# A change to a kernel

A Trainium2 kernel in raw Bass. Each change is traced through the code before it is run; then its result is given, and at the end why.

## The inputs

From the reference program:

~~~python
D_MODEL = 1024
BATCH = 1
SEQ = 512
DEPTH = 1
ATT_PATTERNS = ((128, 1), (512, 4), (2048, 16))
ATT_GROUPS = len(ATT_PATTERNS)
ATT_HEADS = 8
ATT_HEAD_DIM = 64
ATT_WIDTH = ATT_HEADS * ATT_HEAD_DIM
ATT_BLOCK = 128
RWKV_WIDTH = D_MODEL
RWKV_HEAD_DIM = 64
RWKV_HEADS = RWKV_WIDTH // RWKV_HEAD_DIM
DECAY_LORA = 64
AAA_LORA = 64
GATE_LORA = 160
D_FF = 2816
CONV_WIDTH = 3
N_BRANCHES = 2
ATT_IN = ATT_GROUPS * 3 * ATT_WIDTH
RWKV_IN = 3 * RWKV_WIDTH + DECAY_LORA + AAA_LORA + GATE_LORA
GATE_IN = N_BRANCHES * D_MODEL
N_IN = ATT_IN + RWKV_IN + GATE_IN
RMS_EPS = 1e-6
GN_EPS = 64e-5
CHUNK = 64
Q_BLOCK = 128
MLA_HEADS = 8
MLA_NOPE = 64
MLA_ROPE = 32
MLA_QK = MLA_NOPE + MLA_ROPE
MLA_V = 64
Q_LORA = 256
KV_LORA = 128
ROPE_BASE = 10000.0
CA_HEADS = 8
CA_HEAD_DIM = 64
LEFT_CHUNKS = 8
BAND = (LEFT_CHUNKS + 1) * CHUNK
MAX_REL = 256
MLA_WIDTH = MLA_HEADS * MLA_V
CA_WIDTH = CA_HEADS * CA_HEAD_DIM
N_GROUPS = 4
EXPERTS_PER_GROUP = 8
TOP_K = 2
EXPERT_FF = 256
def setup_inputs(seed=0):
    out = dict(first_inputs(seed))
    for name, value in second_inputs(seed + 1).items():
        if name != "x":
            out[name + "_2"] = value
    return out
def setup_inputs(seed=0):
    import zlib
    import numpy as np
    out = dict(_drawn_inputs(seed))
    spreads = {}
    factors = {'norm1_w': 2.967,
     'b_gate': 4.536,
     'w2': 7.34,
     'a0': 4.233,
     'k_k': 4.53,
     'k_a': 3.9,
     'lnx_w': 4.505,
     'lnx_b': 7.19,
     'conv_b': 3.769,
     'g_mix_2': 4.79,
     'g_q_2': 8.0,
     'g_kv_2': 8.0,
     'b_rg_2': 18.691,
     'b_re_2': 17.972,
     'g_final_2': 7.793,
     'g_ffn_2': 5.404}
    for name, (base, spread) in spreads.items():
        noise = np.random.default_rng([zlib.crc32(name.encode()), seed]).standard_normal(out[name].shape)
        drawn = base * np.exp(spread * noise) if base else spread * noise
        out[name] = __import__('jax').numpy.asarray(drawn.astype(out[name].dtype))
    for name, factor in factors.items():
        out[name] = (out[name] * factor).astype(out[name].dtype)
    return out
~~~

## The kernel

This version passes the check below. Parts that the changes do not touch are left out, as marked.

~~~python
from contextlib import ExitStack
import numpy as np
import concourse.bass as bass
from concourse import mybir
F32 = mybir.dt.float32
F32R = mybir.dt.float32r
I32 = mybir.dt.int32
ACT = mybir.ActivationFunctionType
ALU = mybir.AluOpType
AX = mybir.AxisListType
P = 128
T = 512
D = 1024
KT = D // P
R = 4
SLOT = 2048
# ... lines 17 to 23 left out
SLOTS = 64
# ... lines 25 to 34 left out
def shape_constants():
    p = np.arange(P)[:, None]
    parts = []
    at = {}
    def add(name, a):
        at[name] = (sum(x.shape[1] for x in parts), a.shape[1])
        parts.append(np.ascontiguousarray(a, dtype=np.float32))
    add("ident", (p == np.arange(P)[None, :]))
# ... lines 43 to 65 left out
    add("slots", np.broadcast_to(np.arange(SLOTS)[None, :], (P, SLOTS)))
    add("rows", np.broadcast_to(SLOTS * np.arange(32)[None, :], (P, 32)))
    return np.concatenate(parts, axis=1), at
CONSTS, CONST_AT = shape_constants()
NCONST = CONSTS.shape[1]
PHASES = [("ada1", 8), ("lora", 2), ("rkv", 12), ("rw_out", 8), ("qk", 12), ("v", 6), ("at_gate", 4), ("at_out", 4), ("w_o", 4),
          ("up", 22), ("down", 12), ("in2", 9), ("lat2", 14), ("mla_out", 8), ("band_out", 8),
          ("w_out2", 4), ("moe", 96)]
FIRST, _n = {}, 0
for _name, _k in PHASES:
    FIRST[_name] = _n
    _n += _k
STREAMED = (1, 0, 2)
# ... lines 79 to 91 left out
def emptied(quad, product, sub, engine):
    i = PNAMES.index(product)
    n = 2 * sum(engine in who for _, who in PRODUCTS[:i])
    if engine in PRODUCTS[i][1]:
# ... lines 96 to 98 left out
    return quad * PER_QUAD[engine] + n
class Link:
    def __init__(self, eng, sem):
        self.eng, self.sem, self.n, self.off = eng, sem, 0, 0
# ... lines 103 to 108 left out
def build(nc, a, stop=99):
    with ExitStack() as ctx:
# ... lines 111 to 114 left out
        def sem(name):
            return ctx.enter_context(nc.semaphore(name))
        ring = sb("ring", [P, R, SLOT])
# ... lines 118 to 123 left out
        ps = ctx.enter_context(nc.psum_tensor("ps", [P, 8, 512], F32))
        def area(at, *dims):
            n = int(np.prod(dims))
            v = arena[:, at:at + n]
            if len(dims) == 1:
                return v
            if len(dims) == 2:
                return v.rearrange("p (a b) -> p a b", b=dims[1])
            return v.rearrange("p (a b c) -> p a b c", b=dims[1], c=dims[2])
# ... lines 133 to 137 left out
        ident, ones, headones, eye64 = cst("ident"), cst("ones"), cst("headones"), cst("eye64")
        ACC = area(36608, 5, 256)
        ADA_TILE = [area(at, 4, 256) for at in (32512, 33536)]
# ... lines 141 to 160 left out
        def rounded(name, at, *shape):
            return nc.alloc_sbuf_tensor_at(name, [P, *shape], F32R, offset=at)
        H_HIGH = rounded("h_high", offset_of["arena"] + 19456 * 4, KT, T)
        H1_HIGH = rounded("h1_high", offset_of["arena"] + 24320 * 4, KT, T)
        W1_HIGH = rounded("w1_high", offset_of["arena"] + 20224 * 4, 2, SLOT)
        H_LOW = rounded("h_low", offset_of["hT"], KT, T)
        W_HIGH = rounded("w_high", offset_of["arena"] + 23552 * 4, 2, SLOT)
# ... lines 168 to 170 left out
        W_LOW = rounded("w_low", offset_of["ring"], R, SLOT)
# ... lines 172 to 174 left out
        VA = area(14848, 4, T)
        QB, KB, VB = area(16896, 4, T), area(18944, 4, T), area(20992, 4, T)
        BT = area(23040, 8, T)
        CH = area(27136, T)
        COS, SIN = area(27648, T), area(28160, T)
        PROB2 = [[area(28672 + (2 * i + e) * T, T) for e in range(2)] for i in range(2)]
        PROBT2 = [[area(at, T) for at in (30720, 35328)], [area(at, T) for at in (35840, 36352)]]
        DIAG, ONORM = area(37376, 2, P), area(37632, P)
        OA, OB = area(31232, 4, T), area(33280, 4, T)
        LSQ, LRT = area(35328, 3, T), area(36864, 2, T)
        ROT = area(35328, 2, T)
        ANG = area(31232, 4, T)
        BROW = area(33280, 640)
        merged2, gate2 = area(6656, KT, T), area(4096, 2, T)
        H2T = area(4096, 4, D)
        XE = area(8192, 2, 8, 2 * SLOTS)
        PICKED = area(10240, 2, 4, 2 * SLOTS)
        SG, MH, MHT = area(11264, 256), area(11520, 256), area(11776, 2, 2 * SLOTS)
        YO = area(12288, 2, D)
        WR, BRT = area(12288, KT, 36), area(12576, 36)
        RL = area(12672, 4, 36)
        rt_ = [area(12832 + 160 * i, 160) for i in range(12)]
        C2S = small[:, 88:96]
        mod2 = small[:, 96:144]
        rt_e = area(14880, 20)
        MCON = area(14912, 224)
        BEF, SLOT_NO, ROWS = MCON[:, 0:128], MCON[:, 128:192], MCON[:, 192:224]
        SEL, F1, F2 = [area(15136 + 128 * i_, 4, 32) for i_ in range(3)]
        RK, RM = area(15520, 4, 32), area(15648, 4, 34)
        NRD, SINK = area(15844, 4), area(15848, 12)
        IDX = area(15796, 8).bitcast(mybir.dt.uint32)
# ... lines 206 to 211 stand in the diff
        PK = small[:, 144:160].rearrange("p (a b c) -> p a b c", b=2, c=4)
        OMU, OKA, GAIN = small[:, 20:47], small[:, 48:56], small[:, 56:64]
        PLS = [small[:, 64:72], small[:, 72:80]]
        ZERO8 = small[:, 80:88]
        RSTD = sb("rstd", [P, T])[:, :]
        full = [sem(f"full{i}") for i in range(R)]
        half_done = sem("half_done")
        freed = {"A": sem("freed_by_act"), "D": sem("freed_by_dve")}
        act_link, dve_link, pool_link = sem("act_link"), sem("dve_link"), sem("pool_link")
        got_const, got_x, got_lora, got_g2, got_masks, got_x1 = [sem(n) for n in (
            "got_const", "got_x", "got_lora", "got_g2", "got_masks", "got_x1")]
        squared, summed, rooted, normed = sem("squared"), sem("summed"), sem("rooted"), sem("normed")
        consts_made, columned = sem("consts_made"), sem("columns_made")
        ada_full, ada_used = [sem("ada_even_loaded"), sem("ada_odd_loaded")], sem("ada_used")
        scaled = sem("scaled")
        logged = sem("logarithm_made")
        lora_ready = sem("lora_ready")
        made = sem("made")
        emptA, emptD = sem("emptied_by_act"), sem("emptied_by_dve")
        chan, cum, decay, maskp = sem("chan_ready"), sem("cum_ready"), sem("decay_ready"), sem("masked_by_pool")
        stepped, state_ready = sem("stepped"), sem("state_ready")
        y_made, mean_made, var_made, g_made = sem("y_made"), sem("mean_made"), sem("var_made"), sem("g_made")
        y_added, centred, y_sq, y_root, y_final = [sem(n) for n in (
            "y_added", "centred", "y_squared", "y_rooted", "y_final")]
        gate_ready = sem("gate_ready")
        scored, masked, peaked, probbed, turned, turnedS, weighed, outed, diag_made = [sem(n) for n in (
            "scored", "masked", "peaked", "probbed", "turned", "turned_copied", "weighed", "outed", "diagonal_made")]
        h_piece, h_high, w_high, w_low = [sem(n) for n in ("h_piece", "h_high_made", "weights_high_made", "weights_low_made")]
        h1_high, h1_low, w_split, w1_high = [sem(n) for n in ("h1_high_made", "h1_low_made", "weights_split", "weights_cast")]
        convd, silud, hidd = sem("conv_scaled"), sem("silu_ready"), sem("hidden_ready")
        silu_c, got_bias, got_pos, got_router = sem("silu_c"), sem("got_bias"), sem("got_positions"), sem("got_router")
        bias_row, bias_out = sem("bias_row"), sem("bias_out")
        lat_sq, lat_sum, lat_root, lat_ready = [sem("latent_" + n) for n in ("squared", "summed", "rooted", "ready")]
        angled, rotated, band_ready = sem("angled"), sem("sines"), sem("band_ready")
        routed, route_exp, h2_made, h2_ready, selected, ranked, counted, rounds_ready, indexed = [sem(n) for n in (
            "logits_made", "route_exp", "h2_made", "h2_ready", "selected", "ranked", "counted", "rounds_ready", "indexed")]
# ... lines 248 to 253 stand in the diff
        fetched = [sem(f"fetched{i}") for i in range(4)]
        mixed, mix_turned, round_link, half_mixed, round_held = [sem(n) for n in ("mixed", "mix_turned", "round_link", "half_mixed", "round_held")]
        tail_link, out_scaled = sem("tail_link"), sem("out_scaled")
        stored = sem("stored")
        HALVES = {"lora": (0, 3), "rkv": (0, 24), "rw_out": (8, 8), "qk": (12, 12), "v": (6, 6),
                  "at_gate": (8, 0), "at_out": (0, 8), "w_o": (0, 8), "up": (0, 44), "down": (0, 8),
                  "in2": (9, 8), "lat2": (14, 14), "mla_out": (8, 8), "band_out": (8, 8),
                  "w_out2": (0, 8), "moe": (0, 8)}
        BEFORE, na, nd = {}, 0, 0
        for ph, _k in PHASES:
            BEFORE[ph] = {"A": na, "D": nd}
            x_, y_ = HALVES.get(ph, (0, 0))
            na, nd = na + x_, nd + y_
        def full_value(m):
            up0, up1 = FIRST["up"], FIRST["up"] + 22
            ups = sum(1 for x in range(up0, min(m, up1 - 1) + 1) if x % R == m % R)
            return 16 * (m // R + 1 + ups)
        def drain_psum(pe, phase):
            for e in "AD":
                if BEFORE[phase][e]:
                    pe.wait_ge(freed[e], BEFORE[phase][e])
        def bc(v, n):
            return v.unsqueeze(2).broadcast_to([v.shape[0], v.shape[1], n])
        def rep(v, n):
            return v.unsqueeze(1).broadcast_to([v.shape[0], n, v.shape[1]])
        def chunks(v):
            return v.rearrange("p (c k) -> p c k", k=C)
        pairs = [(qt, hp) for qt in (3, 2, 1, 0) for hp in range(4)]
        PROB1 = [[area(20224 + (2 * i + e) * 1280, 1280) for e in range(2)] for i in range(2)]
# ... lines 283 to 285 left out
        def parts1(pair, i):
            qt, hp = pair
# ... lines 288 to 297 left out
            for g, e, bank, at in ((0, 0, 4, 0), (1, 1, 1, 0), (0, 1, 4, 256), (1, 0, 0, 0), (2, 1, 3, 0), (2, 0, 2, 0)):
# ... lines 299 to 301 left out
                scores.append((e, g, q_, k_, ps[:, bank, at:at + n_[g]], offs[g], maskl[g]))
            return {"scores": scores, "ahead": 1, "bank_read": (3, 2, 3, 4, 5, 6), "tiles": len(vals[0]), "values": vals, "scale": 0.125}
        def parts_mla(pair, i):
            qt, hp = pair
# ... lines 306 to 310 left out
        def parts_band(pair, i):
            qt, hp = pair
# ... lines 313 to 324 left out
        def _(sp):
            for src, dst in ((a["consts"][:, 0:CONST_AT["near"][0]], const[:]), (a["cols"], cols[:])):
                sp.dma_start(dst, src).then_inc(got_const, 16)
            xv = a["x"].rearrange("(k p) t -> p k t", p=P)
            n = [0]
            def load(src, parts=P):
                m = n[0]
                n[0] += 1
                if m >= R:
                    sp.wait_ge(half_done, 2 * (m - R) + 2)
                size = src.shape[1] * src.shape[2]
                dst = ring[0:parts, m % R, 0:size].rearrange("p (k c) -> p k c", c=src.shape[2])
                sp.dma_start(dst, src).then_inc(full[m % R], 16)
            def wcols(w, c0, nc_=256):
                return w.rearrange("(k p) c -> p k c", p=P)[:, :, c0:c0 + nc_]
            for j in range(8):
                load(wcols(a["w_ada"], j * 256))
                if j == 1:
                    sp.dma_start(x_in, xv).then_inc(got_x, 16)
            sp.dma_start(W2A2[0:64, :], a["w2"]).then_inc(got_lora, 16)
            sp.dma_start(W2A2[64:128, :], a["a2"]).then_inc(got_lora, 16)
            def load_ada(step):
                for i in ADA_STEPS[step]:
                    if i >= 2:
                        sp.wait_ge(ada_used, i - 1)
                    name, j = ("w_ada", 8 + i // 2) if i < 32 else ("w_ada_2", (i - 32) // 2)
                    rows = a[name].rearrange("(k p) c -> p k c", p=P)[:, i % 2 * 4:i % 2 * 4 + 4]
                    sp.dma_start(ADA_TILE[i % 2], rows[:, :, j * 256:j * 256 + 256]).then_inc(ada_full[i % 2], 16)
# ... lines 353 to 357 left out
            for q in range(4):
                for part in STREAMED:
                    load(wcols(a["w_in"], RW + part * D + q * 256))
# ... lines 361 to 364 left out
            sp.wait_ge(made, 8 * len(PRODUCTS))
            sp.wait_ge(emptD, 4 * PER_QUAD["D"])
            sp.wait_ge(emptA, 4 * PER_QUAD["A"])
            sp.dma_start(G2[:, 0, :], a["g2"][0:128, :]).then_inc(got_g2, 16)
            sp.dma_start(G2[0:32, 1, :], a["g2"][128:160, :]).then_inc(got_g2, 16)
# ... lines 370 to 375 left out
            AFTER = [g * 1536 + part * 512 + c * 256 for g in range(3) for part in range(2) for c in range(2)]
            AFTER += [g * 1536 + 1024 + c * 256 for g in range(3) for c in range(2)] + [7968 + g * 256 for g in range(4)]
            for i, c0 in enumerate(AFTER):
                load_ada(20 + i)
                load(wcols(a["w_in"], c0))
                if i == 3:
                    sp.wait_ge(half_done, 2 * FIRST["qk"])
                    sp.dma_start(masks, a["consts"][:, CONST_AT["near"][0]:CONST_AT["near"][0] + 1792]).then_inc(got_masks, 16)
# ... lines 384 to 387 left out
            for g in range(4):
                load(wcols(a["w_o"], g * 256))
                if g == 0:
                    sp.wait_ge(scored, SCORED[len(pairs)])
                    sp.dma_start(xT, xv).then_inc(got_x1, 16)
            upv = a["w_up"].rearrange("(k p) (g c) -> p g k c", p=P, g=2)
            first = n[0]
            def up_load(m, j):
                for g in range(2):
                    dst = ring[:, m % R, :].rearrange("p (g k c) -> p g k c", g=2, c=P)[:, g]
                    sp.dma_start(dst, upv[:, g, :, j]).then_inc(full[m % R], 8 * 2)
            with sp.Fori(0, 5) as i:
                for j in range(R):
                    m = first + j
                    sp.wait_ge(half_done, i * (2 * R) + (2 * (m - R) + 2))
                    up_load(m, bass.ds(i * (R * P) + j * P, P))
            for j in range(20, 22):
                m = first + j
                sp.wait_ge(half_done, 2 * (m - R) + 2)
                up_load(m, bass.ds(j * P, P))
            n[0] += 22
            dv = a["w_down"].rearrange("(k p) c -> p k c", p=P)
            for mm in range(4):
                for k0, k1 in ((0, 8), (8, 16), (16, 22)):
                    load(dv[:, k0:k1, mm * 256:mm * 256 + 256])
            if stop < 5:
                return
            load(wcols(a["w_in_2"], 0))
            load(wcols(a["w_kvr"], 0))
            load(wcols(a["w_kvr"], 256, 128))
            for c in range(6):
                load(wcols(a["w_in_2"], 416 + c * 256))
            for h in range(8):
                load(wcols(a["w_uq"], h * 256))
            for c in range(4):
                load(wcols(a["w_uk_2"], c * P, P))
            for c in range(2):
                load(wcols(a["w_uv_2"], c * 256))
            for w, at in ((a["w_oa_2"], 1952), (a["w_ob_2"], 1952 + D)):
                for g in range(4):
                    load(wcols(a["w_in_2"], at + g * 256))
                    load(wcols(w, g * 256))
            for g in range(4):
                load(wcols(a["w_out_2"], g * 256))
            if stop < 6:
                return
# ... lines 434 to 452 stand in the diff
        @block.tensor
        def _(pe):
            n = [0]
            def slot():
                m = n[0]
                n[0] += 1
                pe.wait_ge(full[m % R], full_value(m))
                return m
            def half(m, hf, bank, rhs, width=P, kts=KT, out=None, start=True, stop=True, inc=1, cols_=256, slot_=None):
                w = ring[:, m % R, 0:kts * cols_].rearrange("p (k c) -> p k c", c=cols_)
                dst = ps[0:width, bank, :] if out is None else out
                for k in range(kts):
                    mm = pe.matmul(dst, w[:, k, hf * P:hf * P + width], rhs(k),
                                   start=(start and k == 0), stop=(stop and k == kts - 1))
                mm.then_inc(half_done, inc)
            def wait_bank(phase, hh, who):
                cnt = who(hh)
                if cnt:
                    pe.wait_ge(freed[cnt[0]], cnt[1])
            pe.wait_ge(got_const, 32)
            def norm_sum(k_norm):
                pe.wait_ge(squared, k_norm + 1)
                for k in range(KT):
                    mm = pe.matmul(ps[:, 6, :], ones, hT[:, k, :], start=(k == 0), stop=(k == KT - 1))
                mm.then_inc(summed, 1)
            def first_columns(j):
                m = slot()
                w = ring[:, m % R, :].rearrange("p (k c) -> p k c", c=256)
                for hf in range(2):
                    for k in range(KT):
                        mm = pe.matmul(ps[:, 7, 2 * j + hf:2 * j + hf + 1], w[:, k, hf * P:hf * P + P], col("c", k),
                                       start=(k == 0), stop=(k == KT - 1))
                mm.then_inc(half_done, 2)
# ... lines 486 to 619 left out
            def gate_matmuls(count):
                for g in range(gate_at[0], min(gate_at[0] + count, 64)):
# ... lines 622 to 626 left out
                    w = ring[:, gate_slot[0] % R, :].rearrange("p (k c) -> p k c", c=256)
                    mm = pe.matmul(ps[:, GATE_BANKS[i % 2], :], w[:, k, i % 2 * P:i % 2 * P + P], hT[:, k, :],
                                   start=(k == 0), stop=(k == KT - 1))
                    if k == KT - 1:
                        mm.then_inc(half_done, 1)
                gate_at[0] += count
# ... lines 633 to 718 left out
            def split_slot():
                m = slot()
                pe.wait_ge(w_split, m - FIRST["qk"] + 1)
                return [v.rearrange("p (k c) -> p k c", c=256) for v in (W_LOW[:, m % R, :], W1_HIGH[:, m % 2, :])]
            def split_half(wl, wh, hf, bank):
# ... lines 724 to 727 left out
                mm.then_inc(half_done, 1)
# ... lines 729 to 736 left out
            def token_major(phase, count):
                drain_psum(pe, phase)
                for t in range(count):
                    wl, wh = split_slot()
                    for hf in range(2):
# ... lines 742 to 749 left out
                        mm.then_inc(half_done, 1)
# ... lines 751 to 763 left out
            def attend(u0, parts_of, prob, probT):
                def scores(i):
                    pt = parts_of(pairs[i], i)
                    for x, (e, g, q_, k_, out, at, mask) in enumerate(pt["scores"]):
# ... lines 768 to 772 left out
                def turn(i):
                    n_ = parts_of(pairs[i], i)["tiles"]
                    for e in range(2):
                        pe.wait_ge(probbed, 2 * (u0 + i) + e + 1)
                        for t_ in range(n_):
# ... lines 778 to 782 left out
                            mm = pe.transpose(ps[:, 5 + g % 2, t_ % 4 * P:t_ % 4 * P + P],
                                              prob[i % 2][e][:, t_ * P:t_ * P + P], ident)
# ... lines 785 to 833 left out
            def up_slot(m, fv, hbase):
                pe.wait_ge(w_low, fv)
                for g in range(2):
# ... lines 837 to 844 left out
                    mm.then_inc(half_done, 1)
# ... lines 846 to 848 left out
            with pe.Fori(0, 5) as i:
# ... lines 850 to 855 left out
            for mm_ in range(4):
                for part, kts in enumerate((8, 8, 6)):
                    m = n[0]
                    n[0] += 1
                    d = m - FIRST["down"]
                    pe.wait_ge(w_low, 22 + d + 1)
                    wl, wh = [v[:, 0:kts * 256].rearrange("p (k c) -> p k c", c=256) for v in (W_LOW[:, m % R, :], W_HIGH[:, d % 2, :])]
                    for hf in range(2):
                        hh = 2 * mm_ + hf
                        if hh >= 4 and part == 0:
                            pe.wait_ge(freed["D"], BEFORE["down"]["D"] + hh - 3)
                        for k in range(kts):
                            kt = part * 8 + k
# ... lines 869 to 872 left out
                        mm.then_inc(half_done, 1)
# ... lines 874 to 886 left out
            def token_slots(phase, o, count, src, kts):
                for t in range(count):
                    m = slot()
                    w = ring[:, m % R, 0:kts * 256].rearrange("p (k c) -> p k c", c=256)
                    for hf in range(2):
# ... lines 892 to 897 left out
                        mm.then_inc(half_done, 1)
# ... lines 899 to 913 left out
            for t in range(4):
                m = slot()
                for hf in range(2):
                    alternate("lat2", o)
                    w = ring[:, m % R, 0:P]
                    pe.matmul(ps[0:64, o % 4, :], w[:, hf * 64:hf * 64 + 64], KV, start=True, stop=True).then_inc(half_done, 1)
# ... lines 920 to 942 left out
                for k in range(KT):
                    mm = pe.matmul(ps[:, 7, tt * 36:tt * 36 + 36], hT[:, k, tt * P:tt * P + P], WR[:, k, :],
                                   start=(k == 0), stop=(k == KT - 1))
            mm.then_inc(routed, 1)
            for g in range(8):
                if g >= 2:
                    pe.wait_ge(h2_ready, g - 1)
                tt = g // 2
                for k in range(4):
                    mm = pe.transpose(ps[:, 4 + g % 2, k * P:k * P + P], hT[:, g % 2 * 4 + k, tt * P:tt * P + P], ident)
                mm.then_inc(h2_made, 1)
            pe.wait_ge(selected, 1)
            for tt in range(4):
                for t_ in range(tt + 1):
                    mm = pe.matmul(ps[:, 6, tt * 32:tt * 32 + 32], BEF if t_ == tt else ones, SEL[:, t_, :],
                                   start=(t_ == 0), stop=(t_ == tt))
            mm.then_inc(ranked, 1)
            for t_ in range(4):
                mm = pe.matmul(ps[:, 3, 0:32], ones, SEL[:, t_, :], start=(t_ == 0), stop=(t_ == 3))
            mm.then_inc(counted, 1)
            pe.wait_ge(h2_ready, 8)
            pe.wait_ge(rounds_ready, 1)
            rounds = pe.value_load(NRD[0:1, 0:1].bitcast(I32), min_val=1, max_val=T // SLOTS)
            def gather(value, par, hf):
                pe.wait_ge(placed, value)
                for k in range(4):
                    for tt in range(4):
                        mm = pe.matmul(ps[:, hf, k * P:k * P + P], H2T[:, tt, (4 * hf + k) * P:(4 * hf + k + 1) * P],
                                       PICKED[:, par, tt, :], start=(tt == 0), stop=(tt == 3))
# ... lines 972 to 1011 stand in the diff
                    pe.wait_ge(freed["D"], BEFORE["moe"]["D"] + k - 1)
                for tt in range(4):
                    mm = pe.transpose(ps[:, 2 + k % 2, tt * P:tt * P + P], GX[:, tt, k * P:k * P + P], ident)
                mm.then_inc(mix_turned, 1)
            norm_sum(5)
        @block.scalar
        def _(act):
            lg = Link(act, logged)
            act.wait_ge(got_const, 32)
            def norm_squares(k_norm, src):
                act.activation(hT, src, ACT.Square).then_inc(squared, 1)
            def norm_root(k_norm):
                act.wait_ge(summed, k_norm + 1)
                lg.done(act.activation(RSTD, ps[:, 6, :], ACT.Ln, scale=1.0 / D, bias=EPSC))
                act.activation(RSTD, RSTD, ACT.Exp, scale=-0.5, bias=ZERO).then_inc(rooted, 1)
            act.wait_ge(consts_made, 1)
            act.wait_ge(got_x, 16)
            norm_squares(0, x_in)
            norm_root(0)
            if stop < 1:
                return
            act.wait_ge(got_lora, 32)
            for i, (dst, rows) in enumerate(((LOW, P), (GLO, P), (GLO2, 32))):
                act.wait_ge(half_done, 2 * FIRST["lora"] + (1, 2, 4)[i])
                act.activation(dst[0:rows], ps[0:rows, i, :], ACT.Identity,
                               scale=OMU[0:rows, 24 + i:25 + i], bias=ZERO[0:rows]).then_inc(scaled, 1)
            act.wait_ge(freed["D"], BEFORE["lora"]["D"] + 1)
            act.activation(LOW[0:64], LOW[0:64], ACT.Tanh).then_inc(act_link, 1)
            act.wait_ge(freed["D"], BEFORE["lora"]["D"] + 3)
            act.activation(GLO, GLO, ACT.Sigmoid).then_inc(act_link, 1)
# ... lines 1042 to 1047 left out
            def empty_copied(q, name, s, dst):
                made_wait(q, name, s)
                act.activation(dst, ps[:, product_bank(name, s), :], ACT.Copy).then_inc(emptA, 1)
            for q in range(4):
# ... lines 1052 to 1060 left out
                def scale_own(i):
                    part, hf = STREAMED[i // 2], i % 2
                    act.wait_ge(half_done, 2 * FIRST["rkv"] + q * 6 + i + 1)
                    o = part * 8 + 2 * q + hf
                    act.activation(tmp[hf][part], ps[:, (q * 6 + i) % 4, :], ACT.Identity,
# ... lines 1066 to 1112 left out
            def gate_copy(i):
                act.wait_ge(half_done, 2 * FIRST["rw_out"] + i + 1)
# ... lines 1115 to 1126 left out
            def gates(phase):
                for g in range(4):
                    for hf in range(2):
                        i = 2 * g + hf
                        act.wait_ge(half_done, 2 * FIRST[phase] + 4 * g + hf + 1)
# ... lines 1132 to 1143 left out
            def cast_weights(i):
                m = FIRST["qk"] + i
# ... lines 1146 to 1148 left out
                if i >= 2:
                    act.wait_ge(half_done, 2 * (m - 2) + 2)
                act.activation(W1_HIGH[:, m % 2, :], ring[:, m % R, :], ACT.Copy).then_inc(w1_high, 1)
# ... lines 1152 to 1156 left out
            for i in range(12):
                act.wait_ge(half_done, 2 * FIRST["qk"] + 2 * i + 1)
                act.activation(QK[:, 2 * i, :], ps[:, 2 * i % 4, :], ACT.Copy).then_inc(freed["A"], 1)
                cast_weights(i + 2)
            for i in range(6):
                act.wait_ge(half_done, 2 * FIRST["v"] + 2 * i + 1)
# ... lines 1163 to 1165 left out
            for i in range(8):
                act.wait_ge(half_done, 2 * FIRST["at_gate"] + i + 1)
# ... lines 1168 to 1204 left out
            act.wait_ge(half_done, 2 * FIRST["up"])
            norm_squares(1, xT)
            norm_root(1)
            up_first = FIRST["up"]
            def weights_high(j, i=0):
                m = up_first + j
                act.wait_ge(full[m % R], full_value(m) + 32 * i)
                act.activation(W_HIGH[:, j % 2, :], ring[:, m % R, :], ACT.Copy).then_inc(w_high, 1)
            def down_weights_high(d):
                m = FIRST["down"] + d
                size = (2048, 2048, 1536)[d % 3]
                act.wait_ge(full[m % R], full_value(m))
                act.wait_ge(half_done, 2 * (m - 2) + 2)
                act.activation(W_HIGH[:, d % 2, 0:size], ring[:, m % R, 0:size], ACT.Copy).then_inc(w_high, 1)
# ... lines 1219 to 1224 left out
            H0 = 2 * FIRST["up"]
            D0 = BEFORE["up"]["D"]
            def up_scale(jj, hb, cb):
                for g in range(2):
                    act.wait_ge(half_done, hb(2 * jj + g + 1))
# ... lines 1230 to 1236 left out
            def up_col(tap, g, jj, cb):
                base = (COL_AT["conv_w"] + tap * 44 if tap < 3 else COL_AT["conv_b"]) + g * FT
                i = cb(jj)
                return cols[:, base + i:base + i + 1] if isinstance(i, int) else cols[:, bass.ds(i + base, 1)]
# ... lines 1241 to 1245 left out
            with act.Fori(0, 4) as i:
# ... lines 1247 to 1267 left out
            def psum_out(phase, o, dst, src, v):
                act.wait_ge(half_done, 2 * FIRST[phase] + v)
                act.activation(dst, src, ACT.Copy).then_inc(freed["A"], 1)
# ... lines 1271 to 1297 left out
            act.wait_ge(freed["D"], BEFORE["moe"]["D"])
            act.wait_ge(half_done, 2 * FIRST["moe"])
# ... lines 1300 to 1308 left out
            act.activation(SINK[:, 0:1], ZERO, ACT.Copy).then_inc(copied["A"], 1)
# ... lines 1310 to 1312 left out
            rounds = act.value_load(NRD[0:1, 0:1].bitcast(I32), min_val=1, max_val=T // SLOTS)
            ybuf = a["y_scratch"].rearrange("(e t) d -> t e d", t=2 * SLOTS)
            def tokens(value, par, hf):
                act.wait_ge(gathered, value)
                act.activation(XE[:, par, 4 * hf:4 * hf + 4].rearrange("p k s -> p (k s)"), ps[:, hf, :], ACT.Copy).then_inc(xe_ready, 1)
            tokens(1, 0, 0)
            tokens(2, 0, 1)
            with act.Fori(0, rounds) as r:
                with act.Fori(0, 8) as i:
                    for j in range(2):
                        pair = r * 16 + i * 2 + j
                        act.wait_ge(gu_done, pair * 2 + 3)
                        act.activation(SG, ps[:, 2, 0:256], ACT.Silu).then_inc(silu_m, 1)
                        tokens(pair * 2 + 3, 1 - j, 0)
                        tokens(pair * 2 + 4, 1 - j, 1)
                        act.wait_ge(down_made, pair + 2)
                        act.wait_ge(y_stored[j], r * 128 + i * 16 + 16)
                        act.activation(YO[:, j, 0:512], ps[:, 4, :], ACT.Copy).then_inc(copied["A"], 1)
                        act.wait_ge(copied["A"], pair + 2)
                        act.wait_ge(copied["D"], pair + 2)
                        act.dma_start(ybuf[:, bass.ds(i * 2 + j, 1), :].rearrange("t e d -> t (e d)"),
                                      YO[:, j, :]).then_inc(y_stored[j], 16)
                act.wait_ge(mixed, r * 4 + 4)
            act.wait_ge(freed["D"], BEFORE["moe"]["D"] + 8)
# ... lines 1337 to 1339 left out
        def _(pool):
# ... lines 1341 to 1343 left out
            for q in range(4):
                for li, b in enumerate(LEVELS):
                    for s in range(2):
                        dst = tmp[s][6 if li % 2 == 0 else 8]
# ... lines 1348 to 1352 left out
                        pool.tensor_tensor(chunks(dst), chunks(tmp[s][5]), rep(cst(f"level{b}"), NCH), ALU.mult).then_inc(maskp, 1)
            def weights_low(j, value):
                pool.wait_ge(w_high, value)
                slot_ = (FIRST["up"] + j) % R
                pool.tensor_tensor(W_LOW[:, slot_, :], ring[:, slot_, :], W_HIGH[:, j % 2, :].bitcast(F32), ALU.subtract).then_inc(w_low, 1)
            for j in range(2):
                weights_low(j, j + 1)
            with pool.Fori(0, 5) as i:
                for j in range(2, 2 + R):
                    weights_low(j, i * R + (j + 1))
            for d in range(12):
                slot_, size = (FIRST["down"] + d) % R, (2048, 2048, 1536)[d % 3]
                pool.wait_ge(w_high, 22 + d + 1)
                pool.tensor_tensor(W_LOW[:, slot_, 0:size], ring[:, slot_, 0:size], W_HIGH[:, d % 2, 0:size].bitcast(F32),
# ... lines 1367 to 1369 left out
            pool.wait_ge(half_done, 2 * FIRST["in2"])
# ... lines 1371 to 1379 left out
            pool.dma_start(BT, bass.AP(a["bias_scratch"].tensor, 127, [[639, P], [P * 640, 8], [1, T]])).then_inc(got_bias, 16)
            if stop < 6:
                return
            pool.wait_ge(half_done, 2 * FIRST["w_out2"])
# ... lines 1384 to 1389 left out
            rounds = pool.value_load(NRD[0:1, 0:1].bitcast(I32), min_val=1, max_val=T // SLOTS)
            with pool.Fori(0, rounds) as r:
# ... lines 1392 to 1395 left out
                for tt in range(4):
                    for w in range(2):
                        pool.indirect_dma_start(GY[:, 2 * tt + w, :], None, a["y_scratch"],
                                                bass.IndirectOffsetOnAxis(ap=IDX[:, 2 * tt + w:2 * tt + w + 1], axis=0)).then_inc(fetched[tt], 16)
                pool.wait_ge(round_held, r + 1)
        @block.vector
        def _(dve):
# ... lines 1403 to 1434 left out
            def norm_scale(k_norm, src, dst):
                dve.wait_ge(rooted, k_norm + 1)
                lk.done(tt(dst, src, rep(RSTD, KT), ALU.mult))
            def norm_apply(k_norm, src, g, shift, dst, scaled_=False):
                if not scaled_:
                    norm_scale(k_norm, src, dst)
                for k in range(KT):
                    if shift is None:
                        ins = ts(dst[:, k, :], dst[:, k, :], g[:, k:k + 1], None, ALU.mult)
                    else:
                        ins = ts(dst[:, k, :], dst[:, k, :], g[:, k:k + 1], shift[:, k:k + 1], ALU.mult, ALU.add)
# ... lines 1446 to 1449 left out
            dve.wait_ge(half_done, 16)
# ... lines 1451 to 1456 left out
            def shift(dst, bank, mu, rows=P):
# ... lines 1458 to 1460 left out
                stt(dst[0:rows, 1:T], ps[0:rows, bank, 0:T - 1], mu[0:rows], dst[0:rows, 1:T],
                    ALU.mult, ALU.add).then_inc(freed["D"], 1)
            for i, (dst, rows) in enumerate(((LOW, P), (GLO, P), (GLO2, 32))):
                shift(dst, i, col("mu", 24 + i), rows)
# ... lines 1465 to 1467 left out
            def empty_masked(q, name, s, dst, mask):
                made_wait(q, name, s)
                tt(chunks(dst), chunks(ps[:, product_bank(name, s), :]), rep(mask, NCH), ALU.mult).then_inc(emptD, 1)
            def empty_added(q, name, s, dst, src):
                made_wait(q, name, s)
                tt(dst, ps[:, product_bank(name, s), :], src, ALU.add).then_inc(emptD, 1)
            for q in range(4):
                def add_previous(i):
                    part, hf = STREAMED[i // 2], i % 2
                    shift(tmp[hf][part], (q * 6 + i) % 4, col("mu", part * 8 + 2 * q + hf))
# ... lines 1478 to 1578 left out
            def gated(phase, first, gate, merged):
                for i in range(8):
                    g, hf = divmod(i, 2)
                    dve.wait_ge(half_done, 2 * FIRST[phase] + 4 * g + 2 + hf + 1)
# ... lines 1583 to 1588 left out
            for i in range(8):
                dve.wait_ge(half_done, 2 * FIRST["rw_out"] + 8 + i + 1)
# ... lines 1591 to 1600 left out
            def low_weights(i):
                m = FIRST["qk"] + i
# ... lines 1603 to 1605 left out
                tt(W_LOW[:, m % R, :], ring[:, m % R, :], W1_HIGH[:, m % 2, :].bitcast(F32), ALU.subtract).then_inc(w_split, 1)
            low_weights(0)
            low_weights(1)
            for i in range(12):
                dve.wait_ge(half_done, 2 * FIRST["qk"] + 2 * i + 2)
                dve.tensor_copy(QK[:, 2 * i + 1, :], ps[:, (2 * i + 1) % 4, :]).then_inc(freed["D"], 1)
                low_weights(i + 2)
                ada_rest(24 + i)
            for i in range(6):
                dve.wait_ge(half_done, 2 * FIRST["v"] + 2 * i + 2)
# ... lines 1616 to 1624 left out
            def attend(u0, parts_of, prob, OT):
                def peaks(i):
# ... lines 1627 to 1630 left out
                    for x, (e, g, _, _, out, at, mask) in enumerate(pt["scores"]):
                        dve.wait_ge(scored, SCORED[u] + pt["bank_read"][x])
                        dve.tensor_tensor_reduce(out=prob[i % 2][e][:, at:at + mask.shape[1]], in0=out, in1=mask,
# ... lines 1634 to 1641 left out
                def denominators(i):
                    dve.wait_ge(probbed, 2 * (u0 + i) + 2)
                    lk.done(dve.reciprocal(RD, DEN[:, i % 2, :]))
                    tt(DIAG, rep(ident, 2), bc(RD, P), ALU.mult).then_inc(diag_made, 1)
# ... lines 1646 to 1661 left out
            for i in range(8):
                dve.wait_ge(half_done, 2 * FIRST["at_out"] + i + 1)
# ... lines 1664 to 1668 left out
            def residual(phase, gates):
                for i in range(8):
                    if phase == "down":
                        dve.wait_ge(half_done, 2 * FIRST[phase] + 6 * (i // 2) + 4 + i % 2 + 1)
                    else:
                        dve.wait_ge(half_done, 2 * FIRST[phase] + i + 1)
# ... lines 1675 to 1685 left out
            D0, H0 = BEFORE["up"]["D"], 2 * FIRST["up"]
            def up_slot(jj, cb, lbase):
                for g in range(2):
                    dst, bank = cvt[jj % 2][g], (2 * jj + g) % 4
                    dve.wait_ge(convd, 2 * cb(jj) + (g + 1) if isinstance(cb(jj), int) else cb(jj) * 2 + (g + 1))
                    stt(dst[:, 1:T], ps[:, bank, 0:T - 1], up_col(1, g, jj, cb), dst[:, 1:T], ALU.mult, ALU.add).then_inc(dve_link, 1)
                    dve.wait_ge(dve_link, lbase(g + 1))
                    stt(dst[:, 2:T], ps[:, bank, 0:T - 2], up_col(0, g, jj, cb), dst[:, 2:T], ALU.mult, ALU.add).then_inc(freed["D"], 1)
# ... lines 1694 to 1699 left out
                high, low = ((HID_HIGH[:, i, :], HID_LOW[0][:, i, :]) if isinstance(i, int) else
                             [v.rearrange("p a t -> p (a t)") for v in (HID_HIGH[:, bass.ds(i, 1), :], HID_LOW[1][:, bass.ds(i - 2, 1), :])])
# ... lines 1702 to 1706 left out
            def up_col(tap, g, jj, cb):
                base = COL_AT["conv_w"] + tap * 44 + g * FT
                i = cb(jj)
                return cols[:, base + i:base + i + 1] if isinstance(i, int) else cols[:, bass.ds(i + base, 1)]
# ... lines 1711 to 1713 left out
            with dve.Fori(0, 5) as i:
# ... lines 1715 to 1753 left out
            def psum_out(phase, dst, src, v):
                dve.wait_ge(half_done, 2 * FIRST[phase] + v)
                dve.tensor_copy(dst, src).then_inc(freed["D"], 1)
# ... lines 1757 to 1773 left out
            for h in range(8):
                dve.wait_ge(half_done, 2 * FIRST["lat2"] + 2 * h + 2)
# ... lines 1776 to 1802 left out
            def first_max(dst, scratch, x, mx, k):
# ... lines 1804 to 1806 left out
                lk.done(tt(dst, scratch, bc(MX, k), ALU.is_equal))
# ... lines 1808 to 1842 left out
            lk.done(ts(NRD[:, 1:2], NRD[:, 1:2], 1.0 / SLOTS, (SLOTS - 1.0) / SLOTS - 0.5 + 0.5 / SLOTS, ALU.mult, ALU.add))
# ... lines 1844 to 1848 left out
            lk.done(ts(RM[:, :, 32:34], RM[:, :, 0:2], -float(SLOTS), None, ALU.add))
            ts(SINK[:, 4:5], ZERO, 1.0, None, ALU.add).then_inc(copied["D"], 1)
            ts(SINK[:, 6:7], ZERO, 1.0, None, ALU.add).then_inc(down_made, 1)
            ts(SINK[:, 8:9], ZERO, 1.0, None, ALU.add).then_inc(gu_done, 2)
            def place(col_, par, second):
                rank_ = RM[:, :, col_:col_ + 1] if isinstance(col_, int) else RM[:, :, bass.ds(col_, 1)]
                tt(PICKED[:, par, :, second * SLOTS:(second + 1) * SLOTS], SLOT_NO.unsqueeze(1).broadcast_to([P, 4, SLOTS]),
                   rank_.broadcast_to([P, 4, SLOTS]), ALU.is_equal).then_inc(placed, 1)
# ... lines 1857 to 1866 left out
            rounds = dve.value_load(NRD[0:1, 0:1].bitcast(I32), min_val=1, max_val=T // SLOTS)
# ... lines 1868 to 1871 left out
            with dve.Fori(0, rounds) as r:
                ts(RANK_IN, RANK2, 0.0, SLOTS - 1.0, ALU.max, ALU.min).then_inc(round_link, 1)
# ... lines 1874 to 1878 left out
                ts(RANK2, RANK2, -float(SLOTS), None, ALU.add).then_inc(round_link, 1)
                with dve.Fori(0, 8) as i:
                    for j in range(2):
                        pair = r * 16 + i * 2 + j
                        dve.wait_ge(down_made, pair + 1)
                        for second in range(2):
                            place(i * 4 + (2 * j + 2 + second), 1 - j, second)
                        dve.wait_ge(gu_done, pair * 2 + 4)
                        dve.wait_ge(silu_m, pair + 1)
                        tt(MH, ps[:, 3, 0:256], SG, ALU.mult).then_inc(mhid, 1)
                        dve.wait_ge(hid_turned, pair + 1)
                        dve.tensor_copy(MHT.rearrange("p f s -> p (f s)"), ps[:, 6, 0:256]).then_inc(hid_ready, 1)
                        dve.wait_ge(down_made, pair + 2)
                        dve.wait_ge(y_stored[j], r * 128 + i * 16 + 16)
                        dve.tensor_copy(YO[:, j, 512:D], ps[:, 5, :]).then_inc(copied["D"], 1)
                dve.wait_ge(placed, r * 32 + 34)
                ts(RM, RM, -float(SLOTS), None, ALU.add).then_inc(round_link, 1)
# ... lines 1896 to 1911 left out
def kernel(**inputs):
# ... lines 1913 to 1922 left out
    aps["y_scratch"] = nc.dram_tensor("y_scratch", (32 * SLOTS, D), F32, kind="Internal").ap()
# ... lines 1924 to 1958 left out
~~~

## The check

Each version is built for the chip and then run in the instruction-level simulator with its race detector on. The run must end, and the outputs must be finite and agree with the reference within bounds. A version can fail by a data race, a semaphore race, a deadlock, NaN or inf, wrong values, a read of memory that it has not written, or a refusal by the build. The simulator fills memory that was never written with NaN and refuses most reads of bytes that still belong to an earlier tile.

## Change 1, to the kernel above

~~~diff
--- before.py
+++ after.py
@@ -206,6 +206,7 @@
         WGT, ROW0, RANK2, RANK_IN, WGT_IN = [area(15804 + 8 * i_, 8) for i_ in range(5)]
         GY, GX = area(16384, 8, D), area(24576, 4, D)
         EXPERT_W = [ring[:, i, :] for i in range(R)] + [area(28672 + i * SLOT, SLOT) for i in range(2)]
+        SECOND_W = [area(16384 + i * SLOT, SLOT) for i in range(6)]
         EPSC, GNC, ZERO, ONE, ZSINK = [small[:, i:i + 1] for i in range(5)]
         NM, DEN = [small[:, at:at + 4].rearrange("p (a b) -> p a b", b=2) for at in (6, 10)]
         RD = small[:, 14:16]
@@ -248,6 +249,7 @@
         gu_done, down_made, placed, gathered, xe_ready, silu_m, mhid = [sem(n) for n in (
             "gate_up_done", "down_made", "placed", "gathered", "tokens_ready", "moe_silu", "moe_hidden")]
         expert_full = [sem("expert_" + n) for n in ("gate_even", "gate_odd", "up_even", "up_odd", "down_even", "down_odd")]
+        second_full = [sem("second_" + n) for n in ("gate_even", "gate_odd", "up_even", "up_odd", "down_even", "down_odd")]
         hid_turned, hid_ready = sem("moe_hidden_turned"), sem("moe_hidden_ready")
         copied = {"A": sem("result_by_act"), "D": sem("result_by_dve")}
         y_stored = [sem("results_stored_even"), sem("results_stored_odd")]
@@ -434,19 +436,35 @@
             gv = a["w_gate_2"].rearrange("e (k p) f -> p e k f", p=P)
             uv = a["w_up_2"].rearrange("e (k p) f -> p e k f", p=P)
             wd = a["w_down_2"].rearrange("e (k p) d -> p e k d", p=P)
-            sp.wait_ge(half_done, 2 * n[0])
+            PARTS = ((0, gv, 256), (1, uv, 256), (2, wd, D))
+            def expert_load(dst, w, c_, expert, signal):
+                sp.dma_start(dst.rearrange("p (k c) -> p k c", c=c_),
+                             w[:, expert].rearrange("p e k c -> p (e k) c")).then_inc(signal, 16)
+            for part, w, c_ in PARTS:
+                for e in range(2):
+                    sp.wait_ge(half_done, 2 * (n[0] - R) + 2 * min(2 * part + e, R - 1) + 2)
+                    expert_load(EXPERT_W[2 * part + e], w, c_, bass.ds(e, 1), expert_full[2 * part + e])
+            for part, w, c_ in PARTS:
+                for e in range(2):
+                    expert_load(SECOND_W[2 * part + e], w, c_, bass.ds(2 + e, 1), second_full[2 * part + e])
+            for part, w, c_ in PARTS:
+                sp.wait_ge(*((gu_done, 3), (gu_done, 4), (down_made, 2))[part])
+                for e in range(2):
+                    expert_load(EXPERT_W[2 * part + e], w, c_, bass.ds(4 + e, 1), expert_full[2 * part + e])
+            for part, w, c_ in PARTS:
+                sp.wait_ge(*((gu_done, 7), (gu_done, 8), (down_made, 4))[part])
+                for e in range(2):
+                    expert_load(EXPERT_W[2 * part + e], w, c_, bass.ds(6 + e, 1), expert_full[2 * part + e])
             sp.wait_ge(rounds_ready, 1)
             rounds = sp.value_load(NRD[0:1, 0:1].bitcast(I32), min_val=1, max_val=T // SLOTS)
-            with sp.Fori(0, rounds) as r:
-                with sp.Fori(0, 8) as i:
-                    for j in range(2):
-                        pair = r * 16 + i * 2 + j
-                        for part, w, c_ in ((0, gv, 256), (1, uv, 256), (2, wd, D)):
-                            sp.wait_ge(*((gu_done, pair * 2 + 1), (gu_done, pair * 2 + 2), (down_made, pair + 1))[part])
-                            for e in range(2):
-                                dst = EXPERT_W[2 * part + e].rearrange("p (k c) -> p k c", c=c_)
-                                sp.dma_start(dst, w[:, bass.ds(i * 4 + (2 * j + e), 1)].rearrange("p e k c -> p (e k) c")
-                                             ).then_inc(expert_full[2 * part + e], 16)
+            with sp.Fori(2, rounds * 8) as q:
+                quad = sp.snap(q % 8, min_val=0, max_val=7)
+                for j in range(2):
+                    pair = q * 2 + j
+                    for part, w, c_ in PARTS:
+                        sp.wait_ge(*((gu_done, pair * 2 + 1), (gu_done, pair * 2 + 2), (down_made, pair + 1))[part])
+                        for e in range(2):
+                            expert_load(EXPERT_W[2 * part + e], w, c_, bass.ds(quad * 4 + (2 * j + e), 1), expert_full[2 * part + e])
             sp.wait_ge(out_scaled, KT)
             sp.dma_start(a["out"].rearrange("(k p) t -> p k t", p=P), hT).then_inc(stored, 16)
             sp.wait_ge(stored, 16)
@@ -972,40 +990,41 @@
                 mm.then_inc(gathered, 1)
             gather(2, 0, 0)
             gather(2, 0, 1)
-            with pe.Fori(0, rounds) as r:
-                with pe.Fori(0, 8) as i:
-                    for j in range(2):
-                        pair = r * 16 + i * 2 + j
-                        loaded = r * 256 + i * 32 + (j * 16 + 16)
-                        pe.wait_ge(xe_ready, pair * 2 + 2)
-                        for part in range(2):
-                            for k in range(KT):
-                                for e in range(2):
-                                    if k == 0:
-                                        pe.wait_ge(expert_full[2 * part + e], loaded)
-                                    w = EXPERT_W[2 * part + e].rearrange("p (k c) -> p k c", c=256)
-                                    mm = pe.matmul(ps[e * SLOTS:(e + 1) * SLOTS, 2 + part, 0:256],
-                                                   XE[:, j, k, e * SLOTS:(e + 1) * SLOTS], w[:, k, :],
-                                                   start=(k == 0), stop=(k == KT - 1))
-                            mm.then_inc(gu_done, 1)
-                        gather(pair * 2 + 4, 1 - j, 0)
-                        pe.wait_ge(mhid, pair + 1)
-                        for f in range(2):
-                            mm = pe.transpose(ps[:, 6, f * P:f * P + P], MH[:, f * P:f * P + P], ident)
-                        mm.then_inc(hid_turned, 1)
-                        gather(pair * 2 + 4, 1 - j, 1)
-                        pe.wait_ge(hid_ready, pair + 1)
-                        pe.wait_ge(copied["A"], pair + 1)
-                        pe.wait_ge(copied["D"], pair + 1)
+            def expert_pair(pair, j, weights, full_, loaded):
+                pe.wait_ge(xe_ready, pair * 2 + 2)
+                for part in range(2):
+                    for k in range(KT):
                         for e in range(2):
-                            pe.wait_ge(expert_full[4 + e], loaded)
-                        for c in range(2):
-                            for f in range(2):
-                                for e in range(2):
-                                    w = EXPERT_W[4 + e].rearrange("p (k c) -> p k c", c=D)
-                                    mm = pe.matmul(ps[e * SLOTS:(e + 1) * SLOTS, 4 + c, :], MHT[:, f, e * SLOTS:(e + 1) * SLOTS],
-                                                   w[:, f, c * 512:c * 512 + 512], start=(f == 0), stop=(f == 1))
-                        mm.then_inc(down_made, 1)
+                            if k == 0:
+                                pe.wait_ge(full_[2 * part + e], loaded)
+                            w = weights[2 * part + e].rearrange("p (k c) -> p k c", c=256)
+                            mm = pe.matmul(ps[e * SLOTS:(e + 1) * SLOTS, 2 + part, 0:256],
+                                           XE[:, j, k, e * SLOTS:(e + 1) * SLOTS], w[:, k, :],
+                                           start=(k == 0), stop=(k == KT - 1))
+                    mm.then_inc(gu_done, 1)
+                gather(pair * 2 + 4, 1 - j, 0)
+                pe.wait_ge(mhid, pair + 1)
+                for f in range(2):
+                    mm = pe.transpose(ps[:, 6, f * P:f * P + P], MH[:, f * P:f * P + P], ident)
+                mm.then_inc(hid_turned, 1)
+                gather(pair * 2 + 4, 1 - j, 1)
+                pe.wait_ge(hid_ready, pair + 1)
+                pe.wait_ge(copied["A"], pair + 1)
+                pe.wait_ge(copied["D"], pair + 1)
+                for e in range(2):
+                    pe.wait_ge(full_[4 + e], loaded)
+                for c in range(2):
+                    for f in range(2):
+                        for e in range(2):
+                            w = weights[4 + e].rearrange("p (k c) -> p k c", c=D)
+                            mm = pe.matmul(ps[e * SLOTS:(e + 1) * SLOTS, 4 + c, :], MHT[:, f, e * SLOTS:(e + 1) * SLOTS],
+                                           w[:, f, c * 512:c * 512 + 512], start=(f == 0), stop=(f == 1))
+                mm.then_inc(down_made, 1)
+            expert_pair(0, 0, EXPERT_W, expert_full, 16)
+            expert_pair(1, 1, SECOND_W, second_full, 16)
+            with pe.Fori(1, rounds * 8) as q:
+                for j in range(2):
+                    expert_pair(q * 2 + j, j, EXPERT_W, expert_full, q * 32 + j * 16)
             pe.wait_ge(mixed, rounds * 4)
             for k in range(KT):
                 if k >= 2:
~~~

### Trace

1. The diff, hunk by hunk.
 - Hunk 1: new SECOND_W, six views of 2048 words from arena word 16384, so 16384..28672. This covers GY (16384..24576) and GX (24576..28672).
 - Hunk 2: six new semaphores, `second_full`.
 - Hunk 3 (SP): the single wait `sp.wait_ge(half_done, 2 * n[0])` goes. Six first loads into EXPERT_W take stepped waits. Six loads into SECOND_W follow, then loads for pairs 2 and 3 before `rounds_ready`. A single loop over q from 2 to rounds*8 uses `quad = q % 8`.
 - Hunk 4 (PE): the pair body becomes `expert_pair`. Pair 0 uses EXPERT_W, pair 1 uses SECOND_W, and the loop over q from 1 waits for `q * 32 + j * 16`. Banks 2..6 and gathers keep their form.

2. Hunk 1, later users of the bytes. GY is written by the Pool indirect DMAs at the end of a round, and GX after it. SECOND_W is read only in pair 1 of the first round. The waits ahead of the fetches (lines 1392 to 1395) are left out. The fetched rows include results of later pairs, and each store waits for `copied`, which follows `down_made` of its pair. On the printed design, pair 1's reads end long before.

3. Hunk 1, earlier users. QB, KB, VB, BT, CH, COS and SIN lie in 16384..28672. The last first-batch wait precedes the SECOND_W loads on SP. For part 2 it is 2*(n-4) + 2*3 + 2 = 2n, so every streamed matmul is over. Attention and band work feed those matmuls. The overlap is ordered where printed lines show it.

4. Hunk 2, the semaphores: each `second_full` is raised once, to 16, by one DMA, and waited for at 16. The full increment is the value that proves the data landed. The total number of semaphores stays below the 256 on the core, of which some are reserved, by the printed names.

5. Hunk 3, the value of n[0]. The phases before "moe" sum to 8, 10, 22, 30, 42, 48, 52, 56, 60, 82, 94, 103, 117, 125, 133, 137. So FIRST["moe"] = 137. SP's visible tail agrees: in2 is 1+1+1+6 = 9, lat2 is 8+4+2 = 14, mla_out and band_out are 8 each, w_out2 is 4. Some early load lines are left out. However, SP waits with `half_done` values computed from n[0], and ACT, DVE and Pool use FIRST for the same slots, so n[0] is 137.

6. Which ring slot holds each of the last four loads? `load` writes `ring[0:parts, m % R, ...]`. The w_out2 loads are m = 133, 134, 135, 136, in ring slots 1, 2, 3, 0. Since 137 is not a multiple of 4, the oldest live slot is 1, not 0.

7. What does each stepped wait prove? The wait value is 2*133 + 2*min(i, 3) + 2.
 - i = 0: waits for 268, which means m = 133 is finished. It writes EXPERT_W[0] = ring slot 0, whose tenant is m = 136. That tenant is finished only at 2*136 + 2 = 274.
 - i = 1: waits for 270, writes ring slot 1, tenant m = 133, finished at 268. Ordered.
 - i = 2: waits for 272, writes ring slot 2, tenant m = 134, finished at 270. Ordered.
 - i = 3: waits for 274, writes ring slot 3, tenant m = 135, finished at 272. Ordered.
 - i = 4, 5: wait for 274. They write arena 28672..32768, as the old wait allowed.
 Three of four ring loads are later than required, and one is six counts too early.

8. Does anything else protect ring slot 0? SP issued m = 136 after `half_done` >= 2*(136 - 4) + 2 = 266, with `then_inc(full[0], 16)`. The next SP action is the wait for 268, then the DMA of expert 0's gate weights into the same 2048 words. SP never waits for full[0]. At 268 the PE has finished only m = 133. It has m = 134, 135 and 136 ahead, and m = 136 reads `ring[:, m % R, ...]` with m % R = 0. The Trainium skill page on DMA says that DMAs through the same engine or queue are not ordered by it; only a wait on the earlier one's completion semaphore orders them. Two unordered writes to ring slot 0 therefore exist, and the PE's read of m = 136 has nothing ordering it before the second write.

9. Could `half_done` at 268 arrive late enough by construction? The w_out2 phase gives two increments per slot, as `residual` waits for 2*FIRST + i + 1 over eight halves. PE matmuls complete in order, so 268 comes before slots 134 to 136 begin to count. The race is structural, not dependent on a rare schedule. The overwritten weights would also spoil columns 768..1023 of the w_out_2 product if the write wins.

10. Hunk 3, remaining waits. DVE seeds gu_done with 2 and down_made with 1. Pair p gives gu_done 2p+3 and 2p+4, and down_made p+2. Pair 2's loads overwrite pair 0's weights and wait for 3, 4, 2, which match p = 0. Pair 3's loads wait for 7, 8, 4, which match p = 2. In the loop, q = 2, j = 0 is pair 4: it waits for 9, 10, 5, which match p = 3. Experts: quad 2 gives 8 and 9. A middle trip q = 8 gives quad 0, pair 16, experts 0 and 1 of round 1. The last trip q = rounds*8 - 1 gives quad 7, experts 28..31. No overrun.

11. Could loads ahead of `rounds_ready` hang? SP blocks on gu_done 3, which PE reaches after `rounds_ready` without any further SP load. `rounds` >= 1, so pairs 2 and 3 always exist. No cycle.

12. Hunk 4, load counts. EXPERT_W's semaphores reach 16 at pair 0, 32 at pair 2, 48 at pair 3. The PE waits for q*32 + j*16: q = 1 gives 32 and 48; q = 2 gives 64 for pair 4. Counts agree. Pair 1 waits for second_full 16. A later load on each semaphore follows the PE's use of the earlier one, so no two fills are in flight on one semaphore.

13. Hunk 4, banks and handshakes: `xe_ready` pair*2+2, gathers pair*2+4, `mhid`, `hid_ready` and `copied` carry the same values with pair = q*2 + j. ACT and DVE keep pair = r*16 + i*2 + j, the same sequence. j = pair mod 2 in both, so XE parity holds.

14. Weighing. The protocol of the pair loop holds. The fault is the first expert load into ring slot 0 at `half_done` 268, while m = 136 is still being loaded or waits to be read. It occurs on every schedule as a missing order. Wrong values in the w_out_2 product could follow, but the race detector should meet the unordered write first. The forecast is a data race on ring slot 0.

Verdict before the run: it fails with a data race (chance of passing: 3 in 100).

### Result

The version failed with a data race.

~~~text
RaceCondition: Single-core race (core 0)
WRITE(ring) without proper synchronization with prior op WRITE(ring) that updates full0 to 656, but this WRITE only waited on full0 >= 640. Both are SDMA packets (numbered per (queue, engine) ring, over the whole run, in the order their producers registered them): prior is packets on HWDGE queue of SP (qSPDynamicHW) engines 0,1,2,3,4,5,6,7,8,9,10,11,12,13,14,15 (#247 on engine 0); current is packets on HWDGE queue of SP (qSPDynamicHW) engines 0,1,2,3,4,5,6,7,8,9,10,11,12,13,14,15 (#248 on engine 0): same ring (engine 0), but no packet from #247 up to (not including) #248 carries DMB or WB, and [cut]
Prior Instruction I-525 :  SP DMACopy wait:S[half_done]>=266 out=[dt.float32@ring_set:[[8192, 128], [256, 8], [1, 256]]] in=[dt.float32@in_w_out_2_set+768:[[1024, 128], [131072, 8], [1, 256]]] queue=qSPDynamicHW mode=Copy oob_is_err=True cce_op=AluOpType.bypass single_packet=False ant_dge_precooked=True  update:S[full0]+=16
Current Instruction I-527 :  SP DMACopy wait:S[half_done]>=268 out=[dt.float32@ring_set:[[8192, 128], [256, 8], [1, 256]]] in=[dt.float32@in_w_gate_2_set:[[256, 128], [32768, 8], [1, 256]]] queue=qSPDynamicHW mode=Copy oob_is_err=True cce_op=AluOpType.bypass single_packet=False ant_dge_precooked=True  update:S[expert_gate_even]+=16
~~~

## Trying a fix

Step 7 found it: I-525 is m = 136 (wait 266, full0 to 656), and I-527 is expert 0's gate load at 268, which covers only full0 >= 640, from m = 132. Both write ring slot 0. The repair must match each load with its slot's tenant, starting at n[0] % R = 1.

~~~diff
--- before.py
+++ after.py
@@ -441,8 +441,9 @@
                 sp.dma_start(dst.rearrange("p (k c) -> p k c", c=c_),
                              w[:, expert].rearrange("p e k c -> p (e k) c")).then_inc(signal, 16)
-            for part, w, c_ in PARTS:
-                for e in range(2):
-                    sp.wait_ge(half_done, 2 * (n[0] - R) + 2 * min(2 * part + e, R - 1) + 2)
-                    expert_load(EXPERT_W[2 * part + e], w, c_, bass.ds(e, 1), expert_full[2 * part + e])
+            for x in range(6):
+                i = (n[0] + x) % R if x < R else x
+                part, w, c_ = PARTS[i // 2]
+                sp.wait_ge(half_done, 2 * (n[0] - R) + 2 * min(x, R - 1) + 2)
+                expert_load(EXPERT_W[i], w, c_, bass.ds(i % 2, 1), expert_full[i])
             for part, w, c_ in PARTS:
                 for e in range(2):
~~~

Slots 1, 2, 3 and 0 are now refilled at 268, 270, 272 and 274, where m = 133, 134, 135 and 136 end; both arena loads keep 274. Every load keeps its own semaphore, so the new order changes no count. The first fault may have hidden another: SECOND_W shares arena words with GY, GX and earlier tiles, and some waits there are left out. The printed handshakes make a pass likely. Chance of passing: 86 in 100.

The patched version failed with a data race.

~~~text
RaceCondition: Single-core race (core 0)
WRITE(arena) without proper synchronization with prior op WRITE(arena) that updates second_down_even to 16, but this WRITE only waited on second_down_even >= 0. The prior op is SDMA packets on HWDGE queue of SP (qSPDynamicHW) engines 0,1,2,3,4,5,6,7,8,9,10,11,12,13,14,15 (#258 on engine 0).
Prior Instruction I-542 :  SP DMACopy out=[dt.float32@arena_set+24576:[[37888, 128], [1024, 2], [1, 1024]]] in=[dt.float32@in_w_down_2_set+524288:[[1024, 128], [131072, 2], [1, 1024]]] queue=qSPDynamicHW mode=Copy oob_is_err=True cce_op=AluOpType.bypass single_packet=False ant_dge_precooked=True  update:S[second_down_even]+=16
Current Instruction I-16704 : DVE Memset wait:S[dve_link]>=745 out=[dt.float32@arena_set+24576:[[37888, 128], [1, 4096]]] mode=Const constant=0  update:S[dve_link]++1
~~~

### A second try, on top of the first

The first fault is gone; a second that it hid now shows. I-542 writes pair 1's expert 2 down weights to SECOND_W[4], word 16384 + 4 * 2048 = 24576, and raises second_down_even to 16. I-16704 is a DVE Memset to 0 of 4096 words from 24576: all of GX, hence SECOND_W[5] too. It waits for dve_link >= 745 and has seen second_down_even only at 0. Its line is left out, likely shortly before the DVE's round loop. Step 2 placed GX's writes after GY's. A wait for the load would still let zeros replace weights before pair 1 reads them. The two down tiles need other words: EXPERT_W ends at 28672 + 4096 = 32768, and ACC's 36608 + 1280 puts the arena's end at 37888. No printed expert-phase view lies in 32768..36864. OB and PROBT2 there serve attention, which precedes w_out2.

~~~diff
--- before.py
+++ after.py
@@ -207,5 +207,5 @@
         GY, GX = area(16384, 8, D), area(24576, 4, D)
         EXPERT_W = [ring[:, i, :] for i in range(R)] + [area(28672 + i * SLOT, SLOT) for i in range(2)]
-        SECOND_W = [area(16384 + i * SLOT, SLOT) for i in range(6)]
+        SECOND_W = [area(at + i * SLOT, SLOT) for at, count in ((16384, 4), (32768, 2)) for i in range(count)]
         EPSC, GNC, ZERO, ONE, ZSINK = [small[:, i:i + 1] for i in range(5)]
         NM, DEN = [small[:, at:at + 4].rearrange("p (a b) -> p a b", b=2) for at in (6, 10)]
~~~

SECOND_W[0] to [3] end at 24576, where GX starts, and [4] and [5] fill 32768..36864, so the memset meets no weights. No count or wait changes. The printed earlier users of the new words finish before half_done 274. What remains is a left-out use of those words, or a GY fetch not ordered after pair 1. Both look unlikely, since y_stored follows down_made. Chance of passing: 87 in 100.

The patched version passed the check.

The patched version passed. The run confirms both repairs together under the check; it was not run on a chip. The first patch was also run alone, and the ring message was gone. The patch cures both faults and keeps the early loads and the overlap of `SECOND_W` with `GY`. It gives up the issue order: expert 0's gate load is now fourth. That 32768..36864 is free rests partly on left-out lines: `ADA_TILE`, `ACC`, `OA`, `ANG`, `BROW`, `LSQ` and `ROT` reach into these words too, and their last uses are not printed. No further printed place needs mending.

## Why change 1 failed

The rule for the first fault is in the Trainium skill's DMA page: a shared queue does not order two DMAs' writes, and only the earlier one's completion semaphore does. Before the change, `sp.wait_ge(half_done, 2 * n[0])`, 274, stood ahead of every expert load. The PE had by then waited for each last fill of the ring and finished reading it. A chip is exposed too, and m = 136's matmuls could read expert weights.

The second fault has another rule: a buffer may share a tile's words only if its own use, from its load to its last read, ends before the tile's first write (an initial memset is such a write), begins after the tile's last use, or lies between the last read of the tile's contents and the write that replaces them. Before the change nothing in the expert phase was loaded into `GX`, so its memset had no load to meet. Ordering the memset after the load would not do while pair 1 still has to read the weights: the memset must follow that read, or the tiles must lie elsewhere, as in the patched version.

The trace in hindsight. The forecast was right, by the real cause of the first failure, which steps 6 to 8 decided. The recount of 137, 266, 268 and 274 and of the pair values holds. Step 2 rested on left-out lines and was false for `GX`: it placed the writes of `GX` after the fetches of `GY`, and the second run showed a memset of all of `GX` with no order against the load of the down weights. The patched version moves those two tiles and keeps the `GY` overlap, on which step 2 held in the passing run. Step 3 also leaned on unprinted attention lines, and no race appeared there.

To carry over. When one full wait is split into stepped waits over a ring, compute the first index modulo the ring size and match each wait to the slot its load overwrites. Where a buffer is laid over a tile that is used later, locate that tile's first write as well, an initial memset included.
